# Two-layer trunk with two attention branches and routed expert feed-forward

A Trainium2 kernel in raw Bass, and a series of changes to it. Each change is traced through the code, then its result is given.

The kernel keeps 512 tokens and 16 meta rows in SBUF as five tiles of `h` and runs each layer as norm, projections, a windowed and a forget-gated attention branch, a merge, and a feed-forward routed to two experts per row. Each engine has its own instruction stream inside `nc.Block()`, and named semaphores with counted waits order the engines against each other. In the expert part Pool gathers rows of `t_dram` into `xg` by the indices in `tabs`, Tensor transposes and multiplies them for a pair of experts at a time, Scalar and Vector form the gated product, and Pool scatters `ysb` into `y_dram`. Sync streams expert weights into six `wslot` buffers, guarded by `loaded` and `freed`. `clear_all` returns the semaphores to their starting state between two barriers.

## The inputs

The reference program's inputs, by name, type and shape:

~~~text
x: float32 [1, 512, 1024]
meta_tokens: float32 [16, 1024]
norm1_g: float32 [2, 1024]
w_in: float32 [2, 1024, 4360]
qk_gain: float32 [2, 4, 64]
attn_sinks: float32 [2, 8]
b_forget: float32 [2, 8]
b_merge: float32 [2, 2048]
w_o_swa: float32 [2, 512, 1024]
w_o_fox: float32 [2, 512, 1024]
w_out: float32 [2, 1024, 1024]
norm2_g: float32 [2, 1024]
w_router_group: float32 [2, 1024, 4]
b_router_group: float32 [2, 4]
w_router_expert: float32 [2, 1024, 32]
b_router_expert: float32 [2, 32]
w_exp_gate: float32 [2, 32, 1024, 512]
w_exp_up: float32 [2, 32, 1024, 512]
w_exp_down: float32 [2, 32, 512, 1024]
~~~

## The kernel

This version passes the check below. Parts that the changes do not touch are left out, as marked.

~~~python
from contextlib import ExitStack
import concourse.bass as bass
import numpy as np
from concourse import mybir
F32 = mybir.dt.float32
BF16 = mybir.dt.bfloat16
I32 = mybir.dt.int32
U32 = mybir.dt.uint32
ALU = mybir.AluOpType
ACT = mybir.ActivationFunctionType
AX = mybir.AxisListType.X
P = 128
D = 1024
SEQ = 512
META = 16
POS = SEQ + META
DEPTH = 2
HD = 64
HEADS = 8
KV = 2
CHUNK = 64
NT = SEQ // P
TILES = NT + 1
KC = D // P
EPS = 1e-6
NEG = -1e30
LOWEST = -3.0e38
THETA = 10000.0
W_KV = HEADS * HD
W_QB = W_KV + 2 * KV * HD
W_KB = W_QB + 512
W_VB = W_KB + 512
W_F = W_VB + 512
W_G = W_F + HEADS
GROUPS = 4
PER = 8
EXPERTS = GROUPS * PER
FF = 512
FC = FF // P
PAIRS = EXPERTS // 2
CAP = 64
ROUNDS = -(-POS // CAP)
TAB = ROUNDS * P * PAIRS
NOWHERE = 1 << 20
YROWS = 2 * TILES * P
ROWS = [P] * NT + [META]
COL = [META + P * i for i in range(NT)] + [0]
CONST = {}
def constants():
    cols = []
    def put(name, a):
        a = np.asarray(a, np.float32)
        full = np.zeros((P, a.shape[1]), np.float32)
        full[:a.shape[0]] = a
        at = sum(c.shape[1] for c in cols)
        CONST[name] = (at, a.shape[1])
        cols.append(full)
    k = np.arange(P)
    put("ident", np.eye(P))
    put("upto", k[:, None] <= k[None, :])
    put("before", k[:, None] < k[None, :])
    put("ones", np.ones((P, P)))
    put("causal", np.where(k[None, :] > k[:, None], NEG, 0.0))
    key = np.arange(CHUNK + P)
    masked = np.where(k[:, None] < CHUNK, key[None, :] >= 2 * CHUNK, key[None, :] < CHUNK)
    put("window", np.where(masked, NEG, 0.0))
    inv = np.power(np.float32(THETA), -np.arange(0, HD, 2, dtype=np.float32) / np.float32(HD)).astype(np.float32)
    cos, sin = np.zeros((P, TILES, HD), np.float32), np.zeros((P, TILES, HD), np.float32)
    for i in range(TILES):
        ang = (COL[i] + k).astype(np.float32)[:, None] * inv[None, :]
        cos[:, i] = np.concatenate([np.cos(ang), np.cos(ang)], 1)
        sin[:, i] = np.concatenate([-np.sin(ang), np.sin(ang)], 1)
    put("cos", cos.reshape(P, -1))
    put("sin", sin.reshape(P, -1))
    put("down", np.tile(PER - np.arange(PER), (P, 1)))
    e = np.arange(EXPERTS)
    put("ebase", np.tile((e % 2) * CAP * PAIRS + e // 2, (P, 1)))
    put("row", np.arange(TILES)[None, :] * P + k[:, None])
    return np.concatenate(cols, 1)
NCONST = constants().shape[1]
def attention_plan():
    units = [(j, br, h) for j in [NT] + list(range(NT)) for br in (0, 1) for h in range(HEADS)]
    steps, turns, pvs = [], [], 0
    for v in range(len(units) + 5):
        st = {"score": v if v < len(units) else None, "turn": [], "pv": [], "norm": None, "oturn": None}
        if 0 <= v - 1 < len(units):
            j, br, h = units[v - 1]
            if br == 0:
                if j == NT:
                    sets = [[(P - META, META, NT)]]
                elif j == 0:
                    sets = [[(P, P, 0)], [(P - META, META, NT)]]
                else:
                    sets = [[(0, P, j - 1), (P, P, j)]]
            elif j == NT:
                sets = [[(0, META, NT)]]
            else:
                sets = [[(COL[i], P, i) for i in range(j + 1)], [(0, META, NT)]]
            for n, s in enumerate(sets):
                st["turn"].append(len(turns))
                turns.append({"unit": v - 1, "blocks": s, "first": n == 0, "last": n == len(sets) - 1, "o": None})
        if 0 <= v - 2 < len(units):
            st["pv"] = [n for n, t in enumerate(turns) if t["unit"] == v - 2]
        if 0 <= v - 3 < len(units) and units[v - 3][2] == HEADS - 1:
            st["norm"] = v - 3
        if 0 <= v - 4 < len(units) and units[v - 4][2] == HEADS - 1:
            st["oturn"] = len(turns)
            turns.append({"unit": None, "blocks": None, "o": v - 4})
        steps.append(st)
    for st in steps:
        for n in st["pv"]:
            pvs += 1
            turns[n]["pv_count"] = pvs
    return units, steps, turns
def trunk_kernel(nc, x, meta_tokens, norm1_g, w_in, qk_gain, attn_sinks, b_forget, b_merge, w_o_swa, w_o_fox, w_out,
                 norm2_g, w_router_group, b_router_group, w_router_expert, b_router_expert,
                 w_exp_gate, w_exp_up, w_exp_down, const, out):
    ctx = ExitStack()
    with ctx:
        def sb(name, shape, dt=F32):
            return ctx.enter_context(nc.sbuf_tensor(name, shape, dt))
        def sem(name):
            s = ctx.enter_context(nc.semaphore(name))
            sems.append(s)
            return s
        sems = []
        t_dram = nc.dram_tensor("t_rows", (POS, D), F32, kind="Internal").ap()
        y_dram = nc.dram_tensor("y_rows", (YROWS, D), F32, kind="Internal").ap()
        tab_dram = nc.dram_tensor("slot_table", (TAB, 4), U32, kind="Internal").ap()
        cst = sb("cst", [P, NCONST])
        def C(name):
            at, n = CONST[name]
            return cst[:, at:at + n]
        ident, upto, ones = C("ident"), C("upto"), C("ones")
        cosv = C("cos").rearrange("p (t d) -> p t d", d=HD)
        sinv = C("sin").rearrange("p (t d) -> p t d", d=HD)
        identb = sb("identb", [P, P], BF16)
        causalb = sb("causalb", [P, P], BF16)
        windowb = sb("windowb", [P, CHUNK + P], BF16)
        beforeb = sb("beforeb", [P, P], BF16)
        onesb = sb("onesb", [P, P], BF16)
        SLOT = 4096
        wslot = [sb(f"wslot{s}", [P, SLOT]) for s in range(6)]
        h = sb("h", [P, TILES, D])
        xT = sb("xT", [P, KC, POS])
        gainb = sb("gainb", [P, D])
        wr = sb("wr", [P, KC, GROUPS + EXPERTS])
# ... lines 148 to 154 left out
        small = sb("small", [P, 160])
        qaT = sb("qaT", [P, 4, POS])
        qbT = sb("qbT", [P, 4, POS])
        arena = sb("arena", [P, 4 * POS + TILES * 512])
        kbT = arena[:, 0:4 * POS].rearrange("p (c n) -> p c n", c=4)
        vb = arena[:, 4 * POS:4 * POS + TILES * 512].rearrange("p (t n) -> p t n", t=TILES)
        mrgT = arena[:, 0:KC * POS].rearrange("p (c n) -> p c n", c=KC)
        kaT = sb("kaT", [P, KV, POS])
        va = sb("va", [P, TILES, KV * HD])
        work = sb("work", [P, 3104])
        tabs = sb("tabs", [P, PAIRS + 1, 4], U32)
        cnt = sb("cnt", [1, 2], I32)
        idx_g = sb("idx_g", [P, 1], U32)
        idx_s = sb("idx_s", [P, 1], U32)
        gcol = sb("gcol", [P, 1])
        qaf, qbf = (t[:, :, :].rearrange("p c n -> p (c n)") for t in (qaT, qbT))
# ... lines 171 to 174 left out
        PA = work[:, 0:512].rearrange("p (b n) -> p b n", b=2)
        PF = work[:, 512:512 + 2 * POS].rearrange("p (b n) -> p b n", b=2)
        PT = work[:, 1568:2592].rearrange("p (b n) -> p b n", b=2)
# ... lines 178 to 192 left out
        cso = sb("cso", [P, TILES, HEADS])
        ncTt = sb("ncTt", [HEADS, POS])
        ps = ctx.enter_context(nc.psum_tensor("ps", [P, 8, 512], F32))
        s_in = sem("s_in")
# ... lines 197 to 249 left out
        s_scat = sem("s_scat")
        s_tabl = sem("s_tabl")
        e_blank = sem("e_blank")
        e_st = sem("e_st")
        e_idx = sem("e_idx")
        e_gath = sem("e_gath")
        e_xgT = sem("e_xgT")
        e_xT = sem("e_xT")
        e_sg = sem("e_sg")
        e_h = sem("e_h")
        e_hT = sem("e_hT")
        e_hTe = sem("e_hTe")
        e_y = sem("e_y")
        e_scat = sem("e_scat")
        y_in = [sem(f"y_in{i}") for i in range(TILES)]
        y_add = sem("y_add")
        s_blank = sem("s_blank")
        s_out = sem("s_out")
        d_own = sem("d_own")
        p_own = sem("p_own")
        a_own = sem("a_own")
        lo, hi = min(s.num for s in sems), max(s.num for s in sems)
        assert hi - lo + 1 == len(sems)
        blank = wslot[5][:, 0:TAB * 4 // P].bitcast(U32)
        def clear_all():
            nc.all_engine_barrier()
            with nc.Block() as block:
                @block.gpsimd
                def _(pool):
                    pool.dma_reset(range(lo, hi + 1))
                    pool.sem_clear(range(lo, hi + 1))
            nc.all_engine_barrier()
        class Own:
            def __init__(self, eng, s):
                self.eng, self.s, self.n = eng, s, 0
            def link(self, ins):
                self.n += 1
                ins.then_inc(self.s, 1)
                self.eng.wait_ge(self.s, self.n)
        with nc.Block() as block:
            @block.sync
            def _(sp):
                sp.dma_start(cst[:, :], const).then_inc(s_in, 16)
                for i in range(NT):
                    sp.dma_start(h[:, i, :], x[0, i * P:(i + 1) * P, :]).then_inc(s_in, 16)
                sp.dma_start(h[0:META, NT, :], meta_tokens).then_inc(s_in, 16)
                sp.wait_ge(s_in, 16 * (TILES + 1))
                sp.wait_ge(s_tab0, 1)
                sp.dma_start(tab_dram.rearrange("(p r) c -> p (r c)", p=P), blank).then_inc(s_blank, 16)
                sp.wait_ge(s_blank, 16)
            @block.gpsimd
            def _(pool):
                pool.memset(blank, NOWHERE).then_inc(s_tab0, 1)
                pool.memset(halfneg[:, :], -0.5)
                pool.memset(tabs[:, :, :], NOWHERE)
            @block.vector
            def _(dve):
                dve.wait_ge(s_in, 16 * (TILES + 1))
                for dst, name in ((identb, "ident"), (causalb, "causal"), (windowb, "window"), (beforeb, "before"),
                                  (onesb, "ones")):
                    dve.tensor_copy(dst[:, :], C(name))
        clear_all()
        units, steps, turns = attention_plan()
        last_turn = {t["unit"]: n for n, t in enumerate(turns) if t["unit"] is not None}
        oturn_of = {t["o"] // HEADS: n for n, t in enumerate(turns) if t["o"] is not None}
        def block_of(v):
            return v // HEADS
        def pv_upto(v):
            return turns[last_turn[v]]["pv_count"]
        psf = ps[:, :, :].rearrange("p b n -> p (b n)")
        def keys_of(v):
            j, br, _ = units[v]
            if j == NT:
                return META
            return (COL[j] + P if br else (CHUNK if j else META) + P)
        def score_in(v):
            j, br, _ = units[v]
            at = 512 * (2 + 2 * (v % 2)) + (512 - META if br else 0)
            return psf[0:ROWS[j], at:at + keys_of(v)]
        def prob(v):
            return (PF if units[v][1] else PA)[:, v % 2, :]
        def prob_out(v):
            j, br, _ = units[v]
            n = keys_of(v)
            at = 0 if br else (P - META if j == NT else 2 * P - n)
            return prob(v)[0:ROWS[j], at:at + n]
        def evacuate(eng, copy, n):
            t, b = turns[n], n % 2
            src = ps[:, b, :].rearrange("p (c n) -> p c n", c=4)
            if t["o"] is not None:
                j, br, _ = units[t["o"]]
                return copy((qaT, qbT)[br][:, :, COL[j]:COL[j] + ROWS[j]], src[:, :, 0:ROWS[j]])
            r, nk, nb = ROWS[units[t["unit"]][0]], t["blocks"][0][1], len(t["blocks"])
            before = [m for m in range(n % 2, n, 2) if turns[m]["o"] is None]
            if before:
                eng.wait_ge(s_PV, turns[before[-1]]["pv_count"])
            return copy(PT[0:nk, b, :].rearrange("p (c n) -> p c n", c=4)[:, 0:nb, 0:r], src[0:nk, 0:nb, 0:r])
        def sig2(w, br):
            return sig[:, 2 * (w % 2) + br, :]
        CHUNKS = 5
        r_n = [0]
        def r(shape, dt=F32):
            n = int(np.prod(shape))
            at = r_n[0]
            r_n[0] += n
            assert r_n[0] <= 2 * D - D + 64
            v = rbuf[:, at:at + n]
            if dt != F32:
                v = v.bitcast(dt)
            names = "abc"[:len(shape)]
            if len(shape) == 1:
                return v
            return v.rearrange("p (" + " ".join(names) + ") -> p " + " ".join(names),
# ... lines 363 to 378 left out
        def layer(l):
            def L(a):
                return a[bass.ds(l, 1)]
            ORDER = ((w_exp_gate, 0, 3), (w_exp_gate, 1, 0), (w_exp_up, 0, 4), (w_exp_up, 1, 1),
                     (w_exp_down, 0, 5), (w_exp_down, 1, 2))
            def load_expert(sp, w, e, s):
                src = w[bass.ds(l, 1), e]
                if w is w_exp_down:
                    sp.dma_start(wslot[s][:, :].rearrange("p (c n) -> p c n", c=FC),
                                 src.rearrange("a b (c p) n -> p (a b c) n", p=P)).then_inc(loaded[s], 16)
                else:
                    sp.dma_start(wslot[s][:, :], src.rearrange("a b (p c) n -> p (a b c n)", p=P)).then_inc(loaded[s], 16)
            def experts_sync(sp):
                with sp.Fori(1, PAIRS) as i:
                    for w, par, s in ORDER:
                        sp.wait_ge(freed[s], i)
                        load_expert(sp, w, bass.ds(2 * i + par, 1), s)
            def experts_pool(pool):
                token_bound = pool.to_reg(POS - 1)
                row_bound = pool.to_reg(YROWS - 1)
                def stage(idx, col, k):
                    pool.tensor_copy(idx[:, :], tabs[:, col, k:k + 1]).then_inc(e_idx, 1)
                    pool.wait_ge(e_idx, 1)
                    pool.sem_clear(e_idx)
                def gather(col):
                    stage(idx_g, col, 0)
                    pool.indirect_dma_start(out=xg, out_offset=None, in_=t_dram,
                                            in_offset=bass.IndirectOffsetOnAxis(ap=idx_g[:, 0:1], axis=0),
                                            bounds_check=token_bound, oob_is_err=False).then_inc(e_gath, 16)
                pool.memset(xg, 0.0).then_inc(e_blank, 1)
                pool.wait_ge(e_blank, 1)
                gather(slice(0, 1))
                with pool.Fori(0, PAIRS) as i:
                    pool.wait_ge(e_gath, 16 * (i + 1))
                    pool.wait_ge(e_xgT, i + 1)
                    gather(bass.ds(i + 1, 1))
                    pool.tensor_copy(gcol[:, :], tabs[:, bass.ds(i, 1), 2:3].bitcast(F32)).then_inc(e_st, 1)
                    pool.wait_ge(e_y, 2 * (i + 1))
                    stage(idx_s, bass.ds(i, 1), 1)
                    pool.indirect_dma_start(out=y_dram, out_offset=bass.IndirectOffsetOnAxis(ap=idx_s[:, 0:1], axis=0),
                                            in_=ysb, in_offset=None, bounds_check=row_bound,
                                            oob_is_err=False).then_inc(e_scat, 16)
                    pool.wait_ge(e_scat, 16 * (i + 1))
                pool.wait_ge(e_gath, 16 * (PAIRS + 1))
            def experts_tensor(pe):
                def turn_tokens():
                    for c in range(KC):
                        last = pe.transpose(ps[:, 6 + c // 4, (c % 4) * P:(c % 4 + 1) * P], xg[:, c::KC], ident)
                    last.then_inc(e_xgT, 1)
                pe.wait_ge(e_gath, 16)
                turn_tokens()
                with pe.Fori(0, PAIRS) as i:
                    pe.wait_ge(e_xT, 2 * (i + 1))
                    for bank, pair in ((0, (3, 0)), (1, (4, 1))):
                        wa, wb = (wslot[s][:, :].rearrange("p (c n) -> p c n", c=KC) for s in pair)
                        for s in pair:
                            pe.wait_ge(loaded[s], 16 * (i + 1))
                        for c in range(KC):
                            for par, w in ((0, wa), (1, wb)):
                                last = pe.matmul(ps[CAP * par:CAP * (par + 1), bank, :],
                                                 xgT[:, c, CAP * par:CAP * (par + 1)], w[:, c, :],
                                                 start=(c == 0), stop=(c == KC - 1))
                                if c == KC - 1:
                                    last.then_inc(freed[pair[par]], 1)
                    pe.wait_ge(e_gath, 16 * (i + 2))
                    turn_tokens()
                    pe.wait_ge(e_h, i + 1)
                    for c in range(FC):
                        last = pe.transpose(ps[:, 4, c * P:(c + 1) * P], hh[:, c * P:(c + 1) * P], ident)
                    last.then_inc(e_hT, 1)
                    pe.wait_ge(e_hTe, i + 1)
                    pe.wait_ge(e_st, i + 1)
                    for s in (5, 2):
                        pe.wait_ge(loaded[s], 16 * (i + 1))
                    for half in range(2):
                        for c in range(FC):
                            for par, s in ((0, 5), (1, 2)):
                                w = wslot[s][:, :].rearrange("p (c n) -> p c n", c=FC)
                                last = pe.matmul(ps[CAP * par:CAP * (par + 1), 2 + half, :],
                                                 hT[:, c, CAP * par:CAP * (par + 1)],
                                                 w[:, c, half * 512:(half + 1) * 512],
                                                 start=(c == 0), stop=(c == FC - 1))
                                if half == 1 and c == FC - 1:
                                    last.then_inc(freed[s], 1)
            def experts_scalar(act):
                def tokens_out(i):
                    act.wait_ge(e_xgT, i)
                    for k in range(2):
                        act.copy(xgT[:, 4 * k:4 * k + 4, :].rearrange("p c n -> p (c n)"), ps[:, 6 + k, :]).then_inc(e_xT, 1)
                tokens_out(1)
                with act.Fori(0, PAIRS) as i:
                    act.wait_ge(freed[0], i + 1)
                    act.activation(sg, ps[:, 0, :], ACT.Silu).then_inc(e_sg, 1)
                    act.wait_ge(freed[1], i + 1)
                    tokens_out(i + 2)
            def experts_vector(dve):
                with dve.Fori(0, PAIRS) as i:
                    dve.wait_ge(e_sg, i + 1)
                    dve.wait_ge(freed[1], i + 1)
                    dve.tensor_tensor(hh, sg, ps[:, 1, :], ALU.mult).then_inc(e_h, 1)
                    dve.wait_ge(e_hT, i + 1)
                    dve.tensor_copy(hT.rearrange("p c n -> p (c n)"), ps[:, 4, :]).then_inc(e_hTe, 1)
                    dve.wait_ge(freed[2], i + 1)
                    dve.wait_ge(e_st, i + 1)
                    for half in range(2):
                        dve.tensor_scalar(ysb[:, half * 512:(half + 1) * 512], ps[:, 2 + half, :], gcol[:, 0:1], None,
                                          ALU.mult).then_inc(e_y, 1)
            def load_table(pool, rows):
                pool.dma_start(tabs[:, 0:PAIRS, :].rearrange("p m c -> p (m c)"), rows).then_inc(s_tabl, 16)
                pool.wait_ge(s_tabl, 16)
            with nc.Block() as block:
                @block.sync
                def _(sp):
                    w3 = w_in[bass.ds(l, 1)].rearrange("a (p c) n -> p (a c) n", p=P)
                    wo_a = L(w_o_swa).rearrange("a (c p) n -> p (a c) n", p=P)
                    wo_b = L(w_o_fox).rearrange("a (c p) n -> p (a c) n", p=P)
                    wo = L(w_out).rearrange("a (c p) n -> p (a c) n", p=P)
                    def view(s, c):
                        return wslot[s][:, :].rearrange("p (c n) -> p c n", c=c)
                    sp.dma_start(gainb[:, :], L(norm1_g).broadcast_to((P, D))).then_inc(s_g1, 16)
                    kvf = wslot[0][:, 0:KC * 264].rearrange("p (c n) -> p c n", c=KC)
                    sp.dma_start(kvf[:, :, 0:256], w3[:, :, W_KV:W_QB]).then_inc(w_qkv[0], 16)
                    sp.dma_start(kvf[:, :, 256:264], w3[:, :, W_F:W_G]).then_inc(w_f, 16)
                    for c, at in ((1, 0), (2, W_QB), (3, W_KB), (4, W_VB)):
                        sp.dma_start(view(c, KC), w3[:, :, at:at + 512]).then_inc(w_qkv[c], 16)
                    sp.dma_start(view(5, 4), wo_a).then_inc(w_oa, 16)
                    sp.wait_ge(s_xn, TILES)
                    sp.dma_start(gainb[:, :], L(norm2_g).broadcast_to((P, D))).then_inc(s_g2, 16)
                    sp.wait_ge(s_prj, TILES)
                    sp.dma_start(view(0, 4), wo_b).then_inc(w_ob, 16)
                    for n in range(4):
                        s = n + 1
                        sp.wait_ge(s_prj, TILES * (s + 1))
                        for br in range(2):
                            dst = wslot[s][:, :].rearrange("p (c b n) -> p c b n", c=KC, b=2)
                            at = W_G + br * D + n * 256
                            sp.dma_start(dst[:, :, br, :], w3[:, :, at:at + 256]).then_inc(w_gates[n][br], 16)
                    for n in range(2):
                        sp.wait_ge(s_gy, 16 * (n + 1) - 2)
                        sp.dma_start(view(n + 1, 4), wo[:, 4 * n:4 * n + 4, :]).then_inc(w_o[n], 16)
                    free = {3: (s_gy, 16 * 3 - 2), 4: (s_gy, 16 * 4 - 2), 5: (s_gy, 64), 0: (s_gy, 64),
                            1: (s_wo, 2 * TILES), 2: (s_wo, 2 * TILES)}
                    for s in (3, 4, 5, 0, 1, 2):
                        w, par, _ = next(o for o in ORDER if o[2] == s)
                        sp.wait_ge(*free[s])
                        load_expert(sp, w, slice(par, par + 1), s)
                    for k in range(TILES):
                        sp.wait_ge(s_xn, TILES + k + 1)
                        sp.dma_start(t_dram[P * k:P * k + ROWS[k], :], xn[0:ROWS[k], k % 2, :]).then_inc(s_tst[k % 2], 16)
                    experts_sync(sp)
                @block.gpsimd
                def _(pool):
                    own = Own(pool, p_own)
                    with nc.allow_non_contiguous_dma("small parameters"):
                        pool.dma_start(hgain[:, :, :].rearrange("p k n -> p (k n)"),
                                       L(qk_gain).rearrange("a k n -> a (k n)").broadcast_to((P, 4 * HD))).then_inc(s_par, 16)
                        pool.dma_start(sinks[:, :], L(attn_sinks).broadcast_to((P, HEADS))).then_inc(s_par, 16)
                        pool.dma_start(fbias[:, :], L(b_forget).broadcast_to((P, HEADS))).then_inc(s_par, 16)
                        pool.dma_start(gbias_rows[:, :], L(b_merge).rearrange("a (k p) -> (a k) p", p=P)).then_inc(s_par, 16)
                        pool.dma_start(rbias[:, 0:GROUPS], L(b_router_group).broadcast_to((P, GROUPS))).then_inc(s_par, 16)
                        pool.dma_start(rbias[:, GROUPS:], L(b_router_expert).broadcast_to((P, EXPERTS))).then_inc(s_par, 16)
                        pool.dma_start(wr[:, :, 0:GROUPS],
                                       L(w_router_group).rearrange("a (p c) n -> p (a c) n", p=P)).then_inc(s_par, 16)
                        pool.dma_start(wr[:, :, GROUPS:],
                                       L(w_router_expert).rearrange("a (p c) n -> p (a c) n", p=P)).then_inc(s_par, 16)
                    def rsqrt_of_mean(dst, src, n):
                        own.link(pool.tensor_scalar(dst, src, 1.0 / n, EPS, ALU.mult, ALU.add))
                        return pool.tensor_tensor(dst, dst, halfneg[0:dst.shape[0], 0:dst.shape[1]], ALU.pow)
                    def norms(q):
                        for k in range(TILES):
                            r = ROWS[k]
                            pool.wait_ge(s_ss, TILES * q + k + 1)
                            rsqrt_of_mean(rstd[0:r, k:k + 1], ss[0:r, k:k + 1], D).then_inc(s_rstd, 1)
                    norms(0)
                    for u in range(4 * TILES):
                        c, i = divmod(u, TILES)
                        n = KV if c == 0 else HEADS
                        pool.wait_ge(s_hss, u + 1)
                        rsqrt_of_mean(hr[0:ROWS[i], 0:n], hss[0:ROWS[i], 0:n], HD).then_inc(s_hr, 1)
                    norms(1)
                    pool.wait_ge(s_ent, 1)
                    for a in range(2):
                        for i in range(TILES):
                            r = ROWS[i]
                            pool.indirect_dma_start(
                                out=tab_dram, out_offset=bass.IndirectOffsetOnAxis(ap=slot_at[0:r, a, i:i + 1], axis=0),
                                in_=ent[0:r, a, i, :], in_offset=None, bounds_check=TAB - 1,
                                oob_is_err=False).then_inc(s_scat, 16)
                    pool.wait_ge(s_scat, 16 * 2 * TILES)
                    load_table(pool, tab_dram[0:P * PAIRS].rearrange("(p m) c -> p (m c)", p=P))
                    for b in range(2):
                        pool.wait_ge(s_tst[b], 16 * (3 - b))
                    experts_pool(pool)
                @block.scalar
                def _(act):
                    def turned_out(q):
                        for k in range(TILES):
                            r = ROWS[k]
                            for half in range(2):
                                act.wait_ge(s_tp, 2 * (TILES * q + k) + half + 1)
                                src = ps[:, 2 * q + half, :].rearrange("p (c n) -> p c n", c=4)[:, :, 0:r]
                                act.copy(xT[:, 4 * half:4 * half + 4, COL[k]:COL[k] + r], src).then_inc(s_xT, 1)
                    turned_out(0)
                    def head_out(u):
                        c, i = divmod(u, TILES)
                        r = ROWS[i]
                        dst = (kaT, qaT, qbT, kbT)[c]
                        n = KV if c == 0 else 4
                        act.wait_ge(s_qT, u + 1)
                        src = ps[:, u % 2, :].rearrange("p (c n) -> p c n", c=4)[:, 0:n, 0:r]
                        act.copy(dst[:, 0:n, COL[i]:COL[i] + r], src).then_inc(s_qTe, 1)
# ... lines 590 to 607 left out
                    def turn_out(n):
                        t = turns[n]
                        b = n % 2
                        act.wait_ge(s_T, n + 1)
                        evacuate(act, act.copy, n).then_inc(s_Te[b], 1)
                    for v, st in enumerate(steps):
                        if st["score"] is not None:
                            j, br, hd = units[v]
                            r = ROWS[j]
                            act.wait_ge(s_nm, v + 1)
# ... lines 618 to 621 left out
                            act.activation(prob_out(v), score_in(v), ACT.Exp, bias=nm[0:r, v:v + 1],
                                           accum_out=rs[0:r, v:v + 1]).then_inc(s_P, 1)
                        if st["norm"] is not None and units[st["norm"]][1] == 0:
                            n = block_of(st["norm"]) // 2
                            j = units[st["norm"]][0]
                            act.wait_ge(s_skin, n + 1)
                            act.activation(esk[0:ROWS[j], :], den[0:ROWS[j], :], ACT.Exp).then_inc(s_esk, 1)
                        for n in st["turn"] + ([st["oturn"]] if st["oturn"] is not None else []):
                            if n % 2:
                                turn_out(n)
# ... lines 632 to 646 left out
                def _(pe):
# ... lines 648 to 660 left out
                    def turn_heads(u):
                        c, i = divmod(u, TILES)
                        r = ROWS[i]
                        pe.wait_ge(s_qn, u + 1)
                        if u >= 2:
                            pe.wait_ge(s_qTe, u - 1)
                        for k in range(KV if c == 0 else 4):
                            last = pe.transpose(ps[:, u % 2, k * P:k * P + r], qnb[0:r, u % 2, k * P:(k + 1) * P],
                                                ident[0:r, 0:r])
                        last.then_inc(s_qT, 1)
                    for c in range(CHUNKS):
# ... lines 672 to 677 left out
                        for i in range(TILES):
# ... lines 679 to 686 left out
                            last.then_inc(s_prj, 1)
                            if u >= 2 and u - 2 < 4 * TILES:
                                turn_heads(u - 2)
                    pe.wait_ge(s_lf, 1)
# ... lines 691 to 709 left out
                    def score(v):
                        j, br, hd = units[v]
                        r = ROWS[j]
                        if v >= 2:
                            pe.wait_ge(s_P, v - 1)
                        part = slice(HD * (hd % 2), HD * (hd % 2) + HD)
                        b = 2 + 2 * (v % 2)
                        if br == 0:
# ... lines 718 to 739 left out
                    def turn(n):
                        t = turns[n]
                        b = n % 2
                        if n >= 2:
                            pe.wait_ge(s_Te[b], n // 2)
                        if t["o"] is not None:
                            r = ROWS[units[t["o"]][0]]
                            pe.wait_ge(s_on, block_of(t["o"]) + 1)
                            for c in range(4):
                                last = pe.transpose(ps[:, b, c * P:c * P + r], osb[0:r, c * P:(c + 1) * P], ident[0:r, 0:r])
                            last.then_inc(s_T, 1)
                            return
                        v = t["unit"]
                        r = ROWS[units[v][0]]
                        pe.wait_ge(s_P, v + 1)
                        src = prob(v)
                        for k, (at, n_k, _) in enumerate(t["blocks"]):
                            last = pe.transpose(ps[0:n_k, b, k * P:k * P + r], src[0:r, at:at + n_k], ident[0:r, 0:r])
                        last.then_inc(s_T, 1)
                    def times_v(n):
                        t = turns[n]
                        b = n % 2
                        j, br, hd = units[t["unit"]]
                        r = ROWS[j]
                        pe.wait_ge(s_Te[b], n // 2 + 1)
                        if hd == 0 and t["first"] and block_of(t["unit"]) >= 2:
                            pe.wait_ge(s_on, block_of(t["unit"]) - 1)
                        for k, (_, n_k, tile) in enumerate(t["blocks"]):
                            vv = va[0:n_k, tile, HD * (hd // 4):HD * (hd // 4) + HD] if br == 0 else \
                                vb[0:n_k, tile, HD * hd:HD * (hd + 1)]
                            last = pe.matmul(ps[0:r, 6 + br, HD * hd:HD * (hd + 1)], PT[0:n_k, b, k * P:k * P + r], vv,
                                             start=(t["first"] and k == 0),
                                             stop=(t["last"] and k == len(t["blocks"]) - 1))
                        last.then_inc(s_PV, 1)
                    for v, st in enumerate(steps):
                        if st["score"] is not None:
                            score(v).then_inc(s_S, 1)
                        for n in st["turn"]:
                            turn(n)
                        for n in st["pv"]:
                            times_v(n)
                        if st["oturn"] is not None:
                            turn(st["oturn"])
                    for b in range(2):
                        pe.wait_ge(s_Te[b], (len(turns) + 1 - b) // 2)
                    pe.wait_ge(w_oa, 16)
                    pe.wait_ge(w_ob, 16)
                    woA = wslot[5][:, :].rearrange("p (c n) -> p c n", c=4)
                    woB = wslot[0][:, :].rearrange("p (c n) -> p c n", c=4)
                    for w in range(2 * KC):
                        n, half = divmod(w, 2)
                        s = 1 + n // 2
                        cols = slice(264 * half, 264 * (half + 1))
                        bank = 4 * (w % 2)
                        if n % 2 == 0 and half == 0:
                            for br in range(2):
                                pe.wait_ge(w_gates[s - 1][br], 16)
# ... lines 797 to 799 left out
                        for br in range(2):
# ... lines 801 to 803 left out
                            last.then_inc(s_gy, 1)
                        for br, (wo_, oT) in enumerate(((woA, qaT), (woB, qbT))):
                            for k in range(4):
                                last = pe.matmul(ps[:, bank + 2 + br, 0:264], wo_[:, k, n * P:(n + 1) * P],
# ... lines 808 to 844 left out
                def _(dve):
# ... lines 846 to 931 left out
                    dve.wait_ge(s_c, 2)
                    dve.tensor_scalar(ncTt[:, META:POS], ps[0:HEADS, 6, :], -1.0, None, ALU.mult)
                    dve.tensor_scalar(ncTt[:, 0:META], ps[0:HEADS, 5, 64:64 + META], -1.0, None, ALU.mult).then_inc(s_ce, 1)
                    dve.wait_ge(s_qT, 4 * TILES)
                    link(dve.memset(PA[:, :, 0:CHUNK], 0.0))
                    for v, st in enumerate(steps):
                        if st["score"] is not None:
                            j, br, hd = units[v]
                            r = ROWS[j]
                            dve.wait_ge(s_S, v + 1)
                            link(dve.tensor_reduce(mx[0:r, v:v + 1], score_in(v), AX, ALU.max))
                            floor = sinks[0:r, hd:hd + 1] if br == 0 else LOWEST
                            dve.tensor_scalar(nm[0:r, v:v + 1], mx[0:r, v:v + 1], floor, -1.0, ALU.max,
                                              ALU.mult).then_inc(s_nm, 1)
                        for n in st["turn"] + ([st["oturn"]] if st["oturn"] is not None else []):
                            if n % 2 == 0:
                                dve.wait_ge(s_T, n + 1)
                                evacuate(dve, dve.tensor_copy, n).then_inc(s_Te[0], 1)
                        if st["norm"] is not None:
                            u = st["norm"]
                            j, br, _ = units[u]
                            r = ROWS[j]
                            v0 = u - HEADS + 1
# ... lines 955 to 988 left out
                    def b3(a, n):
                        return a.unsqueeze(2).broadcast_to((P, TILES, n))
                    def first_max(src, top, eq, onehot, n):
                        down = C("down")[:, 0:n].unsqueeze(1).broadcast_to((P, TILES, n))
                        link(dve.tensor_reduce(top, src, AX, ALU.max))
                        link(dve.tensor_tensor(eq, src, b3(top, n), ALU.is_equal))
                        link(dve.tensor_tensor(eq, eq, down, ALU.mult))
                        link(dve.tensor_reduce(r_f, eq, AX, ALU.max))
                        link(dve.tensor_tensor(onehot, eq, b3(r_f, n), ALU.is_equal))
# ... lines 998 to 1031 left out
                    for a in range(2):
# ... lines 1033 to 1038 left out
                        link(dve.tensor_copy(r_hf, r_ri))
                        link(dve.scalar_tensor_tensor(out=r_slot, in0=r_rank, scalar=float(PAIRS), in1=r_at, op0=ALU.mult,
                                                      op1=ALU.add))
                        link(dve.scalar_tensor_tensor(out=slot_at[:, a, :], in0=r_hf, scalar=float(CAP * PAIRS), in1=r_slot,
                                                      op0=ALU.mult, op1=ALU.add))
                        link(dve.tensor_copy(ent[:, a, :, 0], C("row")))
# ... lines 1045 to 1053 left out
            with nc.If(rounds > 1):
                with nc.Fori(1, rounds) as rnd:
                    with nc.Block() as block:
                        @block.sync
                        def _(sp):
                            for w, par, s in ORDER:
                                load_expert(sp, w, slice(par, par + 1), s)
                            experts_sync(sp)
                        @block.gpsimd
                        def _(pool):
                            load_table(pool, tab_dram.rearrange("(r p m) c -> r p (m c)", p=P, m=PAIRS)[
                                bass.ds(rnd, 1)].rearrange("r p n -> (r p) n"))
                            experts_pool(pool)
                        @block.scalar
                        def _(act):
                            experts_scalar(act)
                        @block.tensor
                        def _(pe):
                            experts_tensor(pe)
                        @block.vector
                        def _(dve):
                            experts_vector(dve)
# ... lines 1076 to 1078 left out
                def _(sp):
                    for i in range(TILES):
                        for a in range(2):
                            at = (a * TILES + i) * P
                            sp.dma_start(wslot[i][0:ROWS[i], a * D:(a + 1) * D], y_dram[at:at + ROWS[i], :]).then_inc(y_in[i], 16)
                    sp.wait_ge(s_tab0, 1)
                    sp.dma_start(tab_dram.rearrange("(p r) c -> p (r c)", p=P), blank).then_inc(s_blank, 16)
                    sp.wait_ge(s_blank, 16)
                @block.gpsimd
                def _(pool):
                    pool.memset(blank, NOWHERE).then_inc(s_tab0, 1)
                @block.vector
                def _(dve):
                    for i in range(TILES):
                        r_ = ROWS[i]
                        dve.wait_ge(y_in[i], 32)
                        for a in range(2):
                            dve.tensor_tensor(h[0:r_, i, :], h[0:r_, i, :], wslot[i][0:r_, a * D:(a + 1) * D],
                                              ALU.add).then_inc(y_add, 1)
                            dve.wait_ge(y_add, 2 * i + a + 1)
# ... lines 1099 to 1103 left out
            def _(sp):
                for i in range(NT):
                    sp.dma_start(out[0, i * P:(i + 1) * P, :], h[:, i, :]).then_inc(s_out, 16)
                sp.wait_ge(s_out, 16 * NT)
INPUTS = ["x", "meta_tokens", "norm1_g", "w_in", "qk_gain", "attn_sinks", "b_forget", "b_merge", "w_o_swa", "w_o_fox",
          "w_out", "norm2_g", "w_router_group", "b_router_group", "w_router_expert", "b_router_expert", "w_exp_gate",
          "w_exp_up", "w_exp_down"]
def kernel(**inputs):
    import concourse.bacc as bacc
    from concourse.bass_utils import run_bass_kernel_spmd
    nc = bacc.Bacc("TRN2", target_bir_lowering=False, num_devices=1)
    arrays = {f"in_{name}": np.ascontiguousarray(inputs[name]) for name in INPUTS}
    arrays["in_constants"] = constants()
    args = [nc.dram_tensor(name, a.shape, F32, kind="ExternalInput").ap() for name, a in arrays.items()]
    out = nc.dram_tensor("out_0", (1, SEQ, D), F32, kind="ExternalOutput").ap()
    trunk_kernel(nc, *args, out)
    result = run_bass_kernel_spmd(nc, [arrays], core_ids=[0])
    return result.results[0]["out_0"]
~~~

## The check

Each version is built for the chip and then run in the instruction-level simulator with its race detector on. The run must end, and the outputs must be finite and agree with the reference within bounds. A version can fail by a data race (a PSUM bank conflict among them), a semaphore race, a deadlock, NaN or inf, wrong values, a read of memory that it has not written, or a refusal by the build. The simulator fills memory that was never written with NaN and refuses most reads of bytes that still belong to an earlier tile.

## Change 1, to the kernel above

~~~diff
--- before.py
+++ after.py
@@ -124,7 +124,7 @@
             sems.append(s)
             return s
         sems = []
-        t_dram = nc.dram_tensor("t_rows", (POS, D), F32, kind="Internal").ap()
+        t_dram = nc.dram_tensor("t_rows", (TILES * P, D), F32, kind="Internal").ap()
         y_dram = nc.dram_tensor("y_rows", (YROWS, D), F32, kind="Internal").ap()
         tab_dram = nc.dram_tensor("slot_table", (TAB, 4), U32, kind="Internal").ap()
         cst = sb("cst", [P, NCONST])
@@ -394,7 +394,7 @@
                         sp.wait_ge(freed[s], i)
                         load_expert(sp, w, bass.ds(2 * i + par, 1), s)
             def experts_pool(pool):
-                token_bound = pool.to_reg(POS - 1)
+                token_bound = pool.to_reg(TILES * P - 1)
                 row_bound = pool.to_reg(YROWS - 1)
                 def stage(idx, col, k):
                     pool.tensor_copy(idx[:, :], tabs[:, col, k:k + 1]).then_inc(e_idx, 1)
@@ -412,14 +412,16 @@
                     pool.wait_ge(e_gath, 16 * (i + 1))
                     pool.wait_ge(e_xgT, i + 1)
                     gather(bass.ds(i + 1, 1))
+                    pool.wait_ge(e_y, 2 * i)
                     pool.tensor_copy(gcol[:, :], tabs[:, bass.ds(i, 1), 2:3].bitcast(F32)).then_inc(e_st, 1)
                     pool.wait_ge(e_y, 2 * (i + 1))
+                    pool.wait_ge(e_scat, 16 * i)
                     stage(idx_s, bass.ds(i, 1), 1)
                     pool.indirect_dma_start(out=y_dram, out_offset=bass.IndirectOffsetOnAxis(ap=idx_s[:, 0:1], axis=0),
                                             in_=ysb, in_offset=None, bounds_check=row_bound,
                                             oob_is_err=False).then_inc(e_scat, 16)
-                    pool.wait_ge(e_scat, 16 * (i + 1))
                 pool.wait_ge(e_gath, 16 * (PAIRS + 1))
+                pool.wait_ge(e_scat, 16 * PAIRS)
             def experts_tensor(pe):
                 def turn_tokens():
                     for c in range(KC):
@@ -429,6 +431,7 @@
                 turn_tokens()
                 with pe.Fori(0, PAIRS) as i:
                     pe.wait_ge(e_xT, 2 * (i + 1))
+                    pe.wait_ge(e_h, i)
                     for bank, pair in ((0, (3, 0)), (1, (4, 1))):
                         wa, wb = (wslot[s][:, :].rearrange("p (c n) -> p c n", c=KC) for s in pair)
                         for s in pair:
@@ -447,7 +450,7 @@
                         last = pe.transpose(ps[:, 4, c * P:(c + 1) * P], hh[:, c * P:(c + 1) * P], ident)
                     last.then_inc(e_hT, 1)
                     pe.wait_ge(e_hTe, i + 1)
-                    pe.wait_ge(e_st, i + 1)
+                    pe.wait_ge(e_y, 2 * i)
                     for s in (5, 2):
                         pe.wait_ge(loaded[s], 16 * (i + 1))
                     for half in range(2):
@@ -480,6 +483,7 @@
                     dve.tensor_copy(hT.rearrange("p c n -> p (c n)"), ps[:, 4, :]).then_inc(e_hTe, 1)
                     dve.wait_ge(freed[2], i + 1)
                     dve.wait_ge(e_st, i + 1)
+                    dve.wait_ge(e_scat, 16 * i)
                     for half in range(2):
                         dve.tensor_scalar(ysb[:, half * 512:(half + 1) * 512], ps[:, 2 + half, :], gcol[:, 0:1], None,
                                           ALU.mult).then_inc(e_y, 1)
~~~

The change pads `t_dram` and `token_bound` to `TILES * P` rows and lets each expert scatter run into the next pass, with new waits on `e_scat`, `e_y` and `e_h`. Two things are to be checked: whether `ysb` and `idx_s` are rewritten only after the scatter reading them has landed, and whether every `t_dram` row that `gather` fetches has been written.

Each scatter adds 16 to `e_scat`. In pass `i`, Pool runs `pool.wait_ge(e_scat, 16 * i)` before `stage(idx_s, bass.ds(i, 1), 1)`, having queued exactly `i` scatters. Vector waits for the same `16 * i` before its two writes of `ysb`, and scatter `i` waits for those writes through `e_y`, so it cannot add to that count. The Trainium skill's DMA page says that only the full count means the data has landed. Both buffers are therefore rewritten after their reader. The waits for `e_y` at `2 * i` likewise keep `gcol` and PSUM banks 2 and 3 until Vector has read them in pass `i - 1`. The new waits inside the loops look back one pass only, and `16 * PAIRS` covers the last scatter.

`C("row")` holds `P * i + k`, and Pool enters only `ent[0:r, a, i, :]`. Four full tiles give rows 0 to 511 and the 16 meta rows give 512 to 527. The `xn` stores write exactly these, and Pool waits for `s_tst` at 48 and 32, three and two stores. Empty slots hold `NOWHERE`, 1048576, above the bound of 639 and skipped. No entry names rows 528 to 639.

Verdict: it passes the check.

Result: the version passed the check.

## Change 2, on top of change 1

~~~diff
--- before.py
+++ after.py
@@ -124,7 +124,7 @@
             sems.append(s)
             return s
         sems = []
-        t_dram = nc.dram_tensor("t_rows", (TILES * P, D), F32, kind="Internal").ap()
+        t_dram = nc.dram_tensor("t_rows", (POS, D), F32, kind="Internal").ap()
         y_dram = nc.dram_tensor("y_rows", (YROWS, D), F32, kind="Internal").ap()
         tab_dram = nc.dram_tensor("slot_table", (TAB, 4), U32, kind="Internal").ap()
         cst = sb("cst", [P, NCONST])
@@ -394,7 +394,7 @@
                         sp.wait_ge(freed[s], i)
                         load_expert(sp, w, bass.ds(2 * i + par, 1), s)
             def experts_pool(pool):
-                token_bound = pool.to_reg(TILES * P - 1)
+                token_bound = pool.to_reg(POS - 1)
                 row_bound = pool.to_reg(YROWS - 1)
                 def stage(idx, col, k):
                     pool.tensor_copy(idx[:, :], tabs[:, col, k:k + 1]).then_inc(e_idx, 1)
~~~

The change returns `t_dram` to `POS` rows and `token_bound` to `POS - 1`, keeping the newer waits in the expert loops. Two things are to be checked: whether every token row number that `ent` places in column 0 of `tabs` is at most `POS - 1`, and whether the stores of `xn` into `t_dram` end within `POS` rows.

Column 0 of an entry comes from `dve.tensor_copy(ent[:, a, :, 0], C("row"))`, and the constant is `np.arange(TILES)[None, :] * P + k[:, None]`. All 128 partitions are copied, but Pool scatters only `ent[0:r, a, i, :]` with `r = ROWS[i]`. Tiles 0 to 3 give 0 to 511, and tile 4, with 16 rows, gives 512 to 527. `POS - 1` is 527, so every real row number passes the bound. An unfilled slot keeps `NOWHERE`, 1048576, and so does the extra column `PAIRS` of `tabs`, which `load_table` does not touch; with `oob_is_err=False` the gather skips both.

The stores go to `t_dram[P * k:P * k + ROWS[k], :]`. The last one, `k = 4`, covers 512 up to but not including 528, and `POS` is 528, so the tensor is filled exactly. Stores 0, 2 and 4 take `s_tst[0]` to 48, and stores 1 and 3 take `s_tst[1]` to 32; Pool waits for both totals before `experts_pool`. Each row fetched lies inside the tensor and has landed.

Verdict: it passes the check.

Result: the version passed the check.

## Change 3, on top of change 1

~~~diff
--- before.py
+++ after.py
@@ -276,7 +276,6 @@
             with nc.Block() as block:
                 @block.gpsimd
                 def _(pool):
-                    pool.dma_reset(range(lo, hi + 1))
                     pool.sem_clear(range(lo, hi + 1))
             nc.all_engine_barrier()
         class Own:
@@ -396,27 +395,26 @@
             def experts_pool(pool):
                 token_bound = pool.to_reg(TILES * P - 1)
                 row_bound = pool.to_reg(YROWS - 1)
-                def stage(idx, col, k):
-                    pool.tensor_copy(idx[:, :], tabs[:, col, k:k + 1]).then_inc(e_idx, 1)
-                    pool.wait_ge(e_idx, 1)
-                    pool.sem_clear(e_idx)
-                def gather(col):
-                    stage(idx_g, col, 0)
+                def gather(col, count):
+                    pool.tensor_copy(idx_g[:, :], tabs[:, col, 0:1]).then_inc(e_idx, 1)
+                    pool.wait_ge(s_tabl, 16)
+                    pool.wait_ge(e_idx, count)
                     pool.indirect_dma_start(out=xg, out_offset=None, in_=t_dram,
                                             in_offset=bass.IndirectOffsetOnAxis(ap=idx_g[:, 0:1], axis=0),
                                             bounds_check=token_bound, oob_is_err=False).then_inc(e_gath, 16)
                 pool.memset(xg, 0.0).then_inc(e_blank, 1)
                 pool.wait_ge(e_blank, 1)
-                gather(slice(0, 1))
+                gather(slice(0, 1), 1)
                 with pool.Fori(0, PAIRS) as i:
                     pool.wait_ge(e_gath, 16 * (i + 1))
                     pool.wait_ge(e_xgT, i + 1)
-                    gather(bass.ds(i + 1, 1))
-                    pool.wait_ge(e_y, 2 * i)
+                    gather(bass.ds(i + 1, 1), i + 2)
+                    pool.wait_ge(e_scat, 16 * i)
+                    pool.tensor_copy(idx_s[:, :], tabs[:, bass.ds(i, 1), 1:2])
                     pool.tensor_copy(gcol[:, :], tabs[:, bass.ds(i, 1), 2:3].bitcast(F32)).then_inc(e_st, 1)
+                    pool.wait_ge(e_st, i + 1)
+                    pool.wait_ge(s_tabl, 16)
                     pool.wait_ge(e_y, 2 * (i + 1))
-                    pool.wait_ge(e_scat, 16 * i)
-                    stage(idx_s, bass.ds(i, 1), 1)
                     pool.indirect_dma_start(out=y_dram, out_offset=bass.IndirectOffsetOnAxis(ap=idx_s[:, 0:1], axis=0),
                                             in_=ysb, in_offset=None, bounds_check=row_bound,
                                             oob_is_err=False).then_inc(e_scat, 16)
~~~

The change drops `dma_reset`, replaces `stage` with a running count on `e_idx`, and copies `idx_s` ahead of `gcol` with one increment of `e_st` for both. Two things are to be checked: whether `e_st` reaching `i + 1` guarantees that `idx_s` is written before the scatter reads it, and whether `clear_all` leaves `e_idx` and the DMA semaphores at zero before each `experts_pool` run.

The `idx_s` copy carries no increment; the `gcol` copy after it raises `e_st`, and Pool waits for `i + 1` before the scatter. By the skill's GPSIMD page, each Q7 core starts an instruction after finishing its share of the one before, and completion needs all eight cores. Both copies cover the same partitions, so `e_st` at `i + 1` means `idx_s` is written. `pool.wait_ge(e_scat, 16 * i)` protects its previous reader. This place holds.

`e_idx` now climbs to 17 in one run and lies in the cleared range, so `sem_clear` zeroes it; no DMA increments it. The DMA semaphores also read zero, but the software descriptor generator keeps its own count per semaphore of what Pool queued, and without `dma_reset` that count survives.

Each of the `DEPTH = 2` layers queues eight parameter loads on `s_par`, which add 128 per layer. The printed waits in `layer` have no term in `l`, so a clear separates the layers. In the second layer the generator's count is 256 and the semaphore stops at 128. Pool's drain waits for the count and cannot finish.

Verdict: it fails with a semaphore race.

Result: the version failed with a semaphore race.

~~~text
SemaphoreRace: Pool (I-4751) drains, which waits for semaphore $133 s_par to reach 256, the software DGE's count for the DMAs it queued on it, but the semaphore is at 128 after being decremented or cleared without a dma_reset: on hardware Pool is still waiting (dma_reset the semaphore before clearing it).
~~~
